# A change to a kernel

A Trainium2 kernel in Tile for eight cores. Each change is traced through the code before it is run; then its result is given, and at the end why.

## The inputs

From the reference program:

~~~python
D_MODEL = 1024
BATCH = 1
SEQ = 2048
DEPTH = 1
MIX_WIDTH = D_MODEL
CONV_WIDTH = MIX_WIDTH // 2
SGU_WIDTH = MIX_WIDTH - CONV_WIDTH
HEAD_DIM = 64
CONV_HEADS = CONV_WIDTH // HEAD_DIM
SGU_HEADS = SGU_WIDTH // HEAD_DIM
CONV_K = 3
CHUNK = 128
IN_COLS = 3 * CONV_WIDTH + 2 * SGU_WIDTH
D_FF = ((8 * D_MODEL // 3 + 255) // 256) * 256
N_MOD = 6
EPS = 1e-6
kernel_name = "hybrid_shortconv_chunked_sgu_adaln"
_first_inputs = setup_float32
_narrow_inputs = setup_float32
_drawn_inputs = setup_float32
def setup_float32(seed: int = 0) -> dict:
    key = jax.random.key(0)
    ks = jax.random.split(key, 20)
    f32 = jnp.float32
    nrm = lambda k, shape, scale: jax.random.normal(k, shape, f32) * scale
    gain = lambda k, shape: 1.0 + 0.02 * jax.random.normal(k, shape, f32)
    return {
        "x": nrm(ks[0], (BATCH, SEQ, D_MODEL), 1.0),
        "c": nrm(ks[1], (BATCH, D_MODEL), 1.0),
        "w_mod": nrm(ks[2], (DEPTH, D_MODEL, N_MOD * D_MODEL), D_MODEL ** -0.5),
        "b_mod": nrm(ks[3], (DEPTH, N_MOD * D_MODEL), 0.01),
        "norm_mix": gain(ks[4], (DEPTH, D_MODEL)),
        "w_in": nrm(ks[5], (DEPTH, D_MODEL, IN_COLS), D_MODEL ** -0.5),
        "conv_w": nrm(ks[6], (DEPTH, CONV_K, CONV_WIDTH), CONV_K ** -0.5),
        "v_norm": gain(ks[7], (DEPTH, SGU_WIDTH)),
        "w_s": nrm(ks[8], (DEPTH, SGU_HEADS, CHUNK, CHUNK), CHUNK ** -0.5),
        "b_s": gain(ks[9], (DEPTH, SGU_HEADS, CHUNK)),
        "out_norm_a": gain(ks[10], (DEPTH, CONV_WIDTH)),
        "out_norm_b": gain(ks[11], (DEPTH, SGU_WIDTH)),
        "w_out": nrm(ks[12], (DEPTH, MIX_WIDTH, D_MODEL), MIX_WIDTH ** -0.5),
        "norm_ffn": gain(ks[13], (DEPTH, D_MODEL)),
        "w_up": nrm(ks[14], (DEPTH, D_MODEL, 2 * D_FF), D_MODEL ** -0.5),
        "w_down": nrm(ks[15], (DEPTH, D_FF, D_MODEL), D_FF ** -0.5),
        "norm_final": gain(ks[16], (D_MODEL,)),
    }
def setup_float32(seed=0):
    import zlib
    import numpy as np
    out = dict(_first_inputs(seed))
    spreads = {}
    factors = {'b_mod': 3.433,
     'norm_mix': 3.884,
     'v_norm': 8.0,
     'b_s': 8.0,
     'out_norm_a': 7.032,
     'out_norm_b': 7.067,
     'norm_ffn': 4.388,
     'norm_final': 2.906}
    for name, (base, spread) in spreads.items():
        noise = np.random.default_rng([zlib.crc32(name.encode()), seed]).standard_normal(out[name].shape)
        drawn = base * np.exp(spread * noise) if base else spread * noise
        out[name] = __import__('jax').numpy.asarray(drawn.astype(out[name].dtype))
    for name, factor in factors.items():
        out[name] = (out[name] * factor).astype(out[name].dtype)
    return out
def setup_float32(seed=0):
    out = dict(_narrow_inputs(seed))
    wider = {'v_norm': 6.12, 'b_s': 4.27, 'out_norm_a': 3.33, 'out_norm_b': 3.36, 'norm_final': 3.24}
    for name, times in wider.items():
        mean = out[name].mean()
        out[name] = (mean + times * (out[name] - mean)).astype(out[name].dtype)
    return out
def setup_float32(seed=0):
    import zlib
    import numpy as np
    out = dict(_drawn_inputs(seed))
    spreads = {}
    factors = {}
    for name, (base, spread) in spreads.items():
        noise = np.random.default_rng([zlib.crc32(name.encode()), seed]).standard_normal(out[name].shape)
        drawn = base * np.exp(spread * noise) if base else spread * noise
        out[name] = __import__('jax').numpy.asarray(drawn.astype(out[name].dtype))
    for name, factor in factors.items():
        out[name] = (out[name] * factor).astype(out[name].dtype)
    return out
def setup_inputs():
    return {k: jnp.asarray(v).astype(jnp.bfloat16) for k, v in setup_float32(0).items()}
~~~

## The kernel

This version passes the check below.

~~~python
from contextlib import ExitStack
import numpy as np
import concourse.bass as bass
from concourse import mybir
from concourse.libnrt import PhysicalAddress
from concourse.replica_groups import get_dma_mask_from_physical, logical_to_physical_core_id
F32 = mybir.dt.float32
BF = mybir.dt.bfloat16
ALU = mybir.AluOpType
AF = mybir.ActivationFunctionType
ET = mybir.EngineType
D = 1024
R = 256
FF = 2816
NF = FF // 128
EPS = 1e-6
def input_shard_spec():
    eight = ("core_a", "core_b", "hbm")
    return {"c": (None, eight), "w_mod": (None, eight, None)}
def kernel(tc, ins, outs):
    with tc.manual_schedule(), ExitStack() as es:
        body(tc, ins, outs, es)
def body(tc, ins, outs, es):
    nc = tc.nc
    x = ins["x"][0]
    w_in, w_out = ins["w_in"][0], ins["w_out"][0]
    w_up, w_down = ins["w_up"][0], ins["w_down"][0]
    w_mod, b_mod = ins["w_mod"][0], ins["b_mod"][0]
    out = outs[0][0]
    V, S, G, T, SP = nc.vector, nc.scalar, nc.gpsimd, nc.tensor, nc.sync
    cnp = np.zeros((128, 256), np.float32)
    cnp[:, :128] = (np.arange(128)[:, None] % 64 == np.arange(128)[None, :] % 64)
    cnp[:, 128:] = (np.arange(128)[:, None] % 32 == np.arange(128)[None, :] % 32)
    cst_d = nc.inline_tensor(cnp, name="cst_tab")
    msk_d = nc.inline_tensor(
        (np.arange(8)[:, None] > 0).astype(np.float32) * np.ones((8, 128), np.float32), name="msk_tab"
    )
    gf_d = nc.dram_tensor("gf_row", [D], BF)
    cp = es.enter_context(tc.tile_pool(name="cst", bufs=1))
    wp = es.enter_context(tc.tile_pool(name="w", bufs=11))
    tp = es.enter_context(tc.tile_pool(name="tmp", bufs=3))
    pp = es.enter_context(tc.psum_pool(name="ps", bufs=6))
    ps2 = es.enter_context(tc.psum_pool(name="ps2", bufs=2))
    early = tc.tile_pool(name="early", bufs=1)
    ep = early.__enter__()
    def ps_tile(shape, dt, name):
        return pp.tile(shape, dt, tag="acc", name=name)
    def ps_small(shape, dt, name):
        return ps2.tile(shape, dt, tag="small", name=name)
    def after(later, earlier, why):
        tc.add_manual_dep(
            later.ins,
            earlier.ins.name,
            mybir.DependencyInfo(mybir.DependencyClass.Sync, mybir.DependencyReason.DATA),
            reason=why,
        )
    grp = [list(range(8))]
    ev1 = cp.tile([32, 512], BF, name="ev1")
    cc1 = ExitStack()
    cc = cc1.enter_context(tc.collective(replica_groups=grp, shared_outs=[ev1[:]], sems=1))
    cT = cp.tile([128, 1], BF, name="cT")
    SP.dma_start(cT[:], ins["c"][0].rearrange("(k p) -> p k", p=128), allow_slow_non_contiguous=True)
    wm1 = ep.tile([128, 2048], BF, name="wm1")
    SP.dma_start(wm1[:], w_mod[:, 0:2048])
    pid = SP.partition_id()
    row0 = pid * R
    xr = [ep.tile([128, D], BF, name=f"xr{b}") for b in range(2)]
    for b in range(2):
        SP.dma_start(xr[b][:], x[bass.ds(row0 + b * 128, 128), :])
    ident_b = cp.tile([128, 128], BF, name="identb")
    G.memset(ident_b[:], 0.0)
    G.affine_select(
        ident_b[:], ident_b[:], pattern=[[-1, 128]], compare_op=ALU.not_equal, fill=1.0, base=0, channel_multiplier=1
    )
    id32 = cp.tile([32, 8, 4], F32, name="id32")
    G.memset(id32[:], 0.0)
    G.affine_select(
        id32[:], id32[:], pattern=[[-4, 8], [-1, 4]], compare_op=ALU.not_equal, fill=1.0, base=0, channel_multiplier=1
    )
    warm = ep.tile([128, 512], BF, name="warm")
    V.memset(warm[:], 1.0)
    def pe_warm(n, name):
        wps = ps_small([128, 512], F32, name)
        for _ in range(n):
            T.matmul(wps[:], warm[:, 0:128], warm[:], start=True, stop=True)
    halff = cp.tile([128, 2], F32, name="halff")
    V.memset(halff[:], -0.5)
    onesc = cp.tile([128, 1], BF, name="onesc")
    V.memset(onesc[:], 1.0)
    def powm(dst, src):
        G.tensor_tensor(dst, src, halff[: dst.shape[0], : dst.shape[1]], ALU.pow)
    w_loads = []
    def throttled(ins_):
        if len(w_loads) >= 2:
            after(ins_, w_loads[-2], "keep the DMA queues short")
        w_loads.append(ins_)
    def wload(view, kk, name, split=1):
        t = wp.tile([128, 4096], BF, tag="w8", name=name)
        n = view.shape[1] * view.shape[2]
        tv = t[:, :n].rearrange("p (k c) -> p k c", k=kk)
        if split == 1:
            throttled(SP.dma_start(tv, view))
        return tv
    wiv = w_in.rearrange("(k p) c -> p k c", p=128)
    wov = w_out.rearrange("(k p) c -> p k c", p=128)
    wuv = w_up.rearrange("(k p) c -> p k c", p=128)
    wdv = w_down.rearrange("(k p) c -> p k c", p=128)
    wi_v = wload(wiv[:, :, 2048:2560], 8, "wi_v", split=2)
    vrA = ep.tile([56, 128], BF, name="vrA")
    SP.dma_start(vrA[0:48, :], b_mod.rearrange("(k p) -> k p", p=128))
    SP.dma_start(vrA[48:56, :], ins["norm_mix"].rearrange("o (k p) -> (o k) p", p=128))
    SP.dma_start(wi_v[:, 0:2, :], wiv[:, 0:2, 2048:2560])
    dmy = tp.tile([1, 2], F32, tag="dmy", name="dmy")
    S.activation(dmy[:], halff[0:1, :], AF.Gelu_apprx_tanh)
    cth = ep.tile([128, 1], F32, name="cth")
    S.activation(cth[:], cT[:], AF.Tanh, scale=0.5)
    chx = cp.tile([128, 1], F32, name="chx")
    V.tensor_scalar(chx[:], cT[:], 0.5, None, ALU.mult)
    cact = cp.tile([128, 1], BF, name="cact")
    V.scalar_tensor_tensor(cact[:], cth[:], 1.0, chx[:], ALU.add, ALU.mult)
    def matvec(dst, wm, base):
        for g in range(4):
            T.matmul(
                dst[32 * g : 32 * g + 32, :],
                cact[:, 0:1].to_broadcast([128, 32]),
                wm[:, base[g] : base[g] + 512],
                start=True,
                stop=True,
                tile_position=(0, 32 * g),
                skip_group_check=True,
            )
    sel4 = cp.tile([32, 4], BF, name="sel4")
    selr = cp.tile([32, 4], F32, name="selr")
    V.tensor_reduce(selr[:], id32[:].rearrange("p r g -> p g r"), mybir.AxisListType.X, ALU.add)
    V.tensor_copy(sel4[:], selr[:])
    def ev_gather(dst, ev, ntile, start):
        for q in range(ntile):
            T.matmul(
                dst[:, q, :], ev[:, q * 128 : (q + 1) * 128], sel4[:],
                start=start and q == 0, stop=True, skip_group_check=True,
            )
    ssx = cp.tile([128, 2, 2], F32, name="ssx")
    mpx = cp.tile([128, 2], F32, name="mpx")
    mex = cp.tile([128, 2], F32, name="mex")
    rx = cp.tile([128, 2], F32, name="rx")
    xn = [ep.tile([128, D], BF, name=f"xn{b}") for b in range(2)]
    xrp = [ps_tile([128, 8, 128], BF, f"xrp{b}") for b in range(2)]
    xnp = [[ps_tile([128, 4, 128], BF, f"xnp{b}{e}") for e in range(2)] for b in range(2)]
    xT = ep.tile([128, 8, R], BF, name="xT")
    def tr_xr(b):
        for k in range(8):
            T.transpose(xrp[b][:, k, :], xr[b][:, k * 128 : (k + 1) * 128], ident_b[:])
    def tr_xn(b):
        for k in range(8):
            T.transpose(xnp[b][k % 2][:, k // 2, :], xn[b][:, k * 128 : (k + 1) * 128], ident_b[:])
    def x_sq(b):
        XS = 384 if b == 0 else 640
        scr = tp.tile([128, D], BF, tag="scr", name=f"scr{b}")
        S.activation(scr[:, 0:XS], xr[b][:, 0:XS], AF.Square, accum_out=ssx[:, b, 0:1])
        V.scalar_tensor_tensor(
            scr[:, XS:D], xr[b][:, XS:D], 1.0, xr[b][:, XS:D], ALU.mult, ALU.mult, accum_out=ssx[:, b, 1:2]
        )
    def x_mean_pow(b):
        V.tensor_scalar(mpx[:, b : b + 1], ssx[:, b, 1:2], 1.0 / D, EPS, ALU.mult, ALU.add)
        V.scalar_tensor_tensor(
            mex[:, b : b + 1], ssx[:, b, 0:1], 1.0 / D, mpx[:, b : b + 1], ALU.mult, ALU.add
        )
        powm(rx[:, b : b + 1], mex[:, b : b + 1])
    def x_norm(b):
        V.tensor_scalar(xn[b][:], xr[b][:], rx[:, b : b + 1], None, ALU.mult)
    pe_warm(7, "warm0")
    m1p = ps_small([128, 512], F32, "m1p")
    matvec(m1p, wm1, [0, 512, 1024, 1536])
    m1 = cp.tile([128, 512], BF, name="m1")
    m1c = S.activation(m1[:], m1p[:], AF.Copy)
    inc = cc.remote_dma_broadcast_einops(ev1[:], m1[0:128:32, :], remote_sem=cc.sems[0], repeat="R p f -> S (R p) f")
    cc.wait_inc(cc.sems[0], inc, acquire=[ev1[:]])
    x_sq(0)
    x_mean_pow(0)
    for k0, k1 in ((2, 4), (4, 8)):
        l1 = SP.dma_start(wi_v[:, k0:k1, :], wiv[:, k0:k1, 2048:2560])
        after(l1, m1c, "the broadcast goes first")
    w_loads.append(l1)
    wi_u = wload(wiv[:, :, 1536:2048], 8, "wi_u")
    x_sq(1)
    tr_xr(0)
    pe_warm(3, "warm1")
    vtA = cp.tile([128, 56], F32, name="vtA")
    vpA = ps_small([128, 56], BF, "vpA")
    msp = ps_small([128, 4, 4], F32, "msp")
    T.transpose(vpA[:], vrA[:], ident_b[0:56, 0:56])
    for q in range(4):
        T.matmul(
            msp[:, q, :], vrA[0:16, :], ident_b[0:16, q:16:4], start=q == 0, stop=False, skip_group_check=True
        )
    tr_xr(1)
    x_norm(0)
    x_mean_pow(1)
    V.tensor_copy(vtA[:], vpA[:])
    nmT = vtA[:, 48:56]
    ev_gather(msp, ev1, 4, False)
    tr_xn(0)
    S.activation(xT[:, :, 0:128], xrp[0][:], AF.Copy)
    tri = cp.tile([128, 128], BF, name="tri")
    G.memset(tri[:], 1.0)
    G.affine_select(tri[:], tri[:], pattern=[[1, 128]], compare_op=ALU.is_ge, fill=0.0, base=0, channel_multiplier=-1)
    xh = ep.tile([2, D], BF, name="xh")
    prev = SP.snap((pid + 7) % 8)
    SP.dma_start(xh[:], x.rearrange("(r s) d -> r s d", s=R)[bass.ds(prev, 1), R - 2 : R, :].squeeze(0))
    mskt = cp.tile([128, 1], F32, name="mskt")
    SP.dma_start(mskt[:], msk_d[bass.ds(pid, 1), :].rearrange("a p -> p a"))
    wsr = ep.tile([128, 8, 128], BF, name="wsr")
    throttled(SP.dma_start(wsr[:], ins["w_s"][0].rearrange("h i j -> i h j")))
    vrB = ep.tile([32, 128], BF, name="vrB")
    SP.dma_start(vrB[0:8, :], ins["norm_ffn"].rearrange("o (k p) -> (o k) p", p=128))
    SP.dma_start(vrB[8:12, :], ins["out_norm_a"].rearrange("o (k p) -> (o k) p", p=128))
    SP.dma_start(vrB[12:16, :], ins["out_norm_b"].rearrange("o (k p) -> (o k) p", p=128))
    SP.dma_start(vrB[16:20, :], ins["v_norm"].rearrange("o (k p) -> (o k) p", p=128))
    SP.dma_start(vrB[20:32, :], ins["conv_w"][0].rearrange("j (k p) -> (j k) p", p=128))
    wi_c = wload(wiv[:, :, 512:1024], 8, "wi_c")
    bsb = cp.tile([128, 4, 128], BF, name="bsb")
    bsv = ins["b_s"][0].rearrange("(t two) i -> two t i", two=2)
    for two in range(2):
        SP.dma_start(bsb[64 * two : 64 * two + 64, :, :], bsv[two : two + 1].broadcast_to([64, 4, 128]))
    cst = cp.tile([128, 256], F32, name="cstt")
    SP.dma_start(cst[:], cst_d[:, :])
    ssel = {64: cst[:, 0:128], 32: cst[:, 128:256]}
    wi_h = wload(wiv[:, :, 1024:1536], 8, "wi_h")
    wm2 = ep.tile([128, 4096], BF, name="wm2")
    throttled(SP.dma_start(wm2[:], w_mod[:, 2048:6144]))
    wi_b = wload(wiv[:, :, 0:512], 8, "wi_b")
    wo_t = [None, None]
    for half in (1, 0):
        wo_t[half] = wload(wov[:, 4 * half : 4 * half + 4, :], 4, f"wo{half}")
    wu_t = []
    for g0 in range(0, 12, 4):
        wu_t.append(
            (
                wload(wuv[:, :, g0 * 128 : (g0 + 4) * 128], 8, f"wg{g0}"),
                wload(wuv[:, :, FF + g0 * 128 : FF + (g0 + 4) * 128], 8, f"wu{g0}"),
            )
        )
    nfb2 = cp.tile([128, 512], BF, name="nfb2")
    nfb4 = cp.tile([128, 256], BF, name="nfb4")
    s_m = cp.tile([128, 8], F32, name="s_m")
    V.scalar_tensor_tensor(
        s_m[:].rearrange("p (g q) -> p g q", g=2), msp[:, :, 2:4].rearrange("p q g -> p g q"), 1.0,
        nmT.rearrange("p (g q) -> p g q", g=2), ALU.add, ALU.mult,
    )
    sh_t = cp.tile([128, 8], F32, name="sh_m")
    V.tensor_copy(sh_t[:].rearrange("p (g q) -> p g q", g=2), msp[:, :, 0:2].rearrange("p q g -> p g q"))
    sh_m = sh_t[:, 0:8]
    hT = ep.tile([128, 8, R + 2], BF, name="hT")
    vn = ep.tile([128, 2, 512], BF, name="vn")
    ssv = cp.tile([128, 2], F32, name="ssv")
    pv = [ps_tile([128, 512], F32, f"pv{b}") for b in range(2)]
    def h_col(b, k):
        cb = slice(2 + b * 128, 130 + b * 128)
        src = xnp[b][k % 2][:, k // 2, :]
        if k % 2 == 1:
            S.activation(hT[:, k, cb], src, AF.Identity, scale=s_m[:, k : k + 1], bias=sh_m[:, k : k + 1])
        else:
            V.tensor_scalar(hT[:, k, cb], src, s_m[:, k : k + 1], sh_m[:, k : k + 1], ALU.mult, ALU.add)
    def v_mm(b, k):
        T.matmul(
            pv[b][:], hT[:, k, 2 + b * 128 : 130 + b * 128], wi_v[:, k, :], start=k == 0, stop=k == 7
        )
    for k in range(8):
        h_col(0, k)
        if k == 2:
            x_norm(1)
        v_mm(0, k)
        if k == 3:
            tr_xn(1)
    S.activation(xT[:, :, 128:256], xrp[1][:], AF.Copy)
    for k in range(8):
        h_col(1, k)
    scrh = tp.tile([128, D], BF, tag="scr", name="scrh")
    ssh = cp.tile([2, 1], F32, name="ssh")
    V.scalar_tensor_tensor(scrh[0:2, :], xh[:], 1.0, xh[:], ALU.mult, ALU.mult, accum_out=ssh[:])
    meh = cp.tile([2, 1], F32, name="meh")
    V.tensor_scalar(meh[:], ssh[:], 1.0 / D, EPS, ALU.mult, ALU.add)
    rh = cp.tile([2, 1], F32, name="rh")
    powm(rh[:], meh[:])
    xhn = ep.tile([2, D], BF, name="xhn")
    V.tensor_scalar(xhn[:], xh[:], rh[:, 0:1], None, ALU.mult)
    for k in range(8):
        v_mm(1, k)
    cc1.close()
    ev2 = ep.tile([32, 1024], BF, name="ev2")
    cc2 = ExitStack()
    cc = cc2.enter_context(tc.collective(replica_groups=grp, shared_outs=[ev2[:]], sems=1))
    vg = []
    for b in range(2):
        vgt = tp.tile([128, 512], BF, tag="vg", name=f"vg{b}")
        S.activation(vgt[:], pv[b][:], AF.Gelu_apprx_tanh)
        vg.append(vgt)
        sq = tp.tile([128, 512], BF, tag="vsq", name=f"vsq{b}")
        S.activation(sq[:], vg[b][:], AF.Square, accum_out=ssv[:, b : b + 1])
    wsT = ep.tile([128, 8, 128], BF, name="wsT")
    wsp = ps_tile([128, 8, 128], BF, "wsp")
    gu = ep.tile([128, 4, R], BF, name="gu")
    def u_tile(t):
        pu = ps_tile([128, R], F32, f"pu{t}")
        for k in range(8):
            T.matmul(pu[:], wi_u[:, k, t * 128 : (t + 1) * 128], hT[:, k, 2:], start=k == 0, stop=k == 7)
        return pu
    pus = [u_tile(0)]
    for h in range(8):
        T.transpose(wsp[:, h, :], wsr[:, h, :], ident_b[:])
    V.tensor_tensor(wsT[:], wsp[:], tri[:].unsqueeze(1).to_broadcast([128, 8, 128]), ALU.mult)
    mev = cp.tile([128, 2], F32, name="mev")
    V.tensor_scalar(mev[:], ssv[:], 1.0 / 512, EPS, ALU.mult, ALU.add)
    rv = cp.tile([128, 2], F32, name="rv")
    powm(rv[:], mev[:])
    pus.append(u_tile(1))
    ph = ps_small([128, 8, 2], BF, "xhp")
    for k in range(8):
        T.transpose(ph[:, k, :], xhn[:, k * 128 : (k + 1) * 128], ident_b[0:2, 0:2])
    t1 = cp.tile([128, 8, 2], F32, name="hh1")
    V.tensor_tensor(t1[:], ph[:], s_m[:].unsqueeze(2).to_broadcast([128, 8, 2]), ALU.mult)
    t2 = cp.tile([128, 8, 2], F32, name="hh2")
    V.tensor_tensor(t2[:], t1[:], sh_m.unsqueeze(2).to_broadcast([128, 8, 2]), ALU.add)
    V.tensor_scalar(hT[:, :, 0:2], t2[:], mskt[:, 0:1], None, ALU.mult)
    vpB = ps_small([128, 32], BF, "vpB")
    T.transpose(vpB[:], vrB[:], ident_b[0:32, 0:32])
    vt = cp.tile([128, 32], F32, name="vt")
    V.tensor_copy(vt[:], vpB[:])
    nfT, gaT, gbT, gvT = vt[:, 0:8], vt[:, 8:12], vt[:, 12:16], vt[:, 16:20]
    def cwT(j, k):
        return vt[:, 20 + j * 4 + k : 21 + j * 4 + k]
    for b in range(2):
        V.tensor_scalar(vn[:, b, :], vg[b][:], rv[:, b : b + 1], None, ALU.mult)
    pus.append(u_tile(2))
    pus.append(u_tile(3))
    for t in range(4):
        S.activation(gu[:, t, :], pus[t][:], AF.Gelu_apprx_tanh)
    S.activation(dmy[:], halff[0:1, :], AF.Silu)
    yb = ep.tile([128, 4, R], BF, name="yb")
    ya = ep.tile([128, 4, R], BF, name="ya")
    cv = ep.tile([128, 4, R], BF, name="cv")
    yn = ep.tile([128, 8, R], BF, name="yn")
    css, sqb, czs = [], [], []
    def mix(t):
        pm = ps_tile([128, 2, 128], F32, f"pm{t}")
        for b in range(2):
            for hh in range(2):
                T.matmul(
                    pm[64 * hh : 64 * hh + 64, b, :],
                    vn[:, b, t * 128 + 64 * hh : t * 128 + 64 * hh + 64],
                    wsT[:, 2 * t + hh, :],
                    start=b == 0,
                    stop=b == 1,
                    tile_position=(0, 64 * hh),
                    skip_group_check=True,
                )
        tm = tp.tile([128, 2, 128], BF, tag="tm", name=f"tm{t}")
        V.scalar_tensor_tensor(
            tm[:], pm[:], gvT[:, t : t + 1], bsb[:, t : t + 1, :].to_broadcast([128, 2, 128]), ALU.mult, ALU.add
        )
        G.tensor_tensor(yb[:, t, :], tm[:].rearrange("p b i -> p (b i)"), gu[:, t, :], ALU.mult)
    def sq_yb(t):
        sq = tp.tile([128, R], BF, tag="ysq", bufs=4, name=f"ysqb{t}")
        S.activation(sq[:], yb[:, t, :], AF.Square)
        sqb.append(sq)
    def c_tile(t):
        pc = ps_tile([128, R + 2], F32, f"pc{t}")
        for k in range(8):
            T.matmul(pc[:], wi_c[:, k, t * 128 : (t + 1) * 128], hT[:, k, :], start=k == 0, stop=k == 7)
        cs = tp.tile([128, R + 2], BF, tag="cs", bufs=4, name=f"cs{t}")
        S.activation(cs[:], pc[:], AF.Copy)
        css.append(cs)
    def h_tile(t):
        phh = ps_tile([128, R + 2], F32, f"phc{t}")
        for k in range(8):
            T.matmul(phh[:], wi_h[:, k, t * 128 : (t + 1) * 128], hT[:, k, :], start=k == 0, stop=k == 7)
        z = tp.tile([128, R + 2], BF, tag="z", name=f"z{t}")
        V.tensor_tensor(z[:], phh[:], css[t][:], ALU.mult)
        c0 = tp.tile([128, R], F32, tag="c0", name=f"c0{t}")
        S.activation(c0[:], z[:, 0:R], AF.Copy, scale=cwT(0, t))
        c1 = tp.tile([128, R], F32, tag="c1", name=f"c1{t}")
        if t == 3:
            V.scalar_tensor_tensor(c1[:], z[:, 1 : R + 1], cwT(1, t), c0[:], ALU.mult, ALU.add)
            c01 = c1
        else:
            S.activation(c1[:], z[:, 1 : R + 1], AF.Copy, scale=cwT(1, t))
            c01 = tp.tile([128, R], F32, tag="c01", name=f"c01{t}")
            G.tensor_tensor(c01[:], c0[:], c1[:], ALU.add)
        czs.append((z, c01))
    def conv_tail(t):
        z, c01 = czs[t]
        V.scalar_tensor_tensor(cv[:, t, :], z[:, 2 : R + 2], cwT(2, t), c01[:], ALU.mult, ALU.add)
    c_tile(0)
    c_tile(1)
    for t in range(4):
        mix(t)
    c_tile(2)
    sq_yb(0)
    c_tile(3)
    for t in range(1, 4):
        sq_yb(t)
    h_tile(0)
    h_tile(1)
    m2 = ep.tile([128, 1024], BF, name="m2")
    for hf in range(2):
        m2p = ps_tile([128, 512], F32, f"m2p{hf}")
        matvec(m2p, wm2, [g * 1024 + hf * 512 for g in range(4)])
        if hf == 0:
            V.tensor_copy(m2[:, hf * 512 : hf * 512 + 512], m2p[:])
        else:
            S.activation(m2[:, hf * 512 : hf * 512 + 512], m2p[:], AF.Copy)
    inc = cc.remote_dma_broadcast_einops(ev2[:], m2[0:128:32, :], remote_sem=cc.sems[0], repeat="R p f -> S (R p) f")
    cc.wait_inc(cc.sems[0], inc, acquire=[ev2[:]])
    cc2.close()
    spb = ps_small([128, 2], F32, "ssyb")
    for b in range(2):
        for t in range(4):
            T.matmul(spb[:, b : b + 1], sqb[t][:, b * 128 : (b + 1) * 128], onesc[:], start=t == 0, stop=t == 3)
    meb = cp.tile([128, 2], F32, name="meyb")
    V.tensor_scalar(meb[:], spb[:], 1.0 / 512, EPS, ALU.mult, ALU.add)
    rrb = cp.tile([128, 2], BF, name="ryb")
    powm(rrb[:], meb[:])
    conv_tail(0)
    h_tile(2)
    conv_tail(1)
    h_tile(3)
    bpb = []
    def yb_bcast():
        bpb.append(ps_small([128, R], BF, "rbypb"))
        for b in range(2):
            T.transpose(bpb[0][:, b * 128 : (b + 1) * 128], rrb[:, b : b + 1].to_broadcast([128, 128]), ident_b[:])
    def yn_b(t):
        V.scalar_tensor_tensor(yn[:, 4 + t, :], yb[:, t, :], gbT[:, t : t + 1], bpb[0][:], ALU.mult, ALU.mult)
    halves = [slice(0, 128), slice(128, 256)]
    rra = [cp.tile([128, 1], BF, name=f"rya{b}") for b in range(2)]
    sqa = [[], []]
    def b_pair(b, q, mid=None):
        rs = halves[b]
        pb = ps_tile([128, 2, 128], F32, f"pb{b}{q}")
        for i in range(2):
            t = 2 * q + i
            if i == 1 and mid is not None:
                mid()
            for k in range(8):
                T.matmul(
                    pb[:, i, :], wi_b[:, k, t * 128 : (t + 1) * 128], hT[:, k, 2 + b * 128 : 130 + b * 128],
                    start=(k == 0 and i == 0), stop=k == 7, skip_group_check=True,
                )
        V.tensor_tensor(ya[:, 2 * q : 2 * q + 2, rs], pb[:], cv[:, 2 * q : 2 * q + 2, rs], ALU.mult)
        sq = tp.tile([128, 2, 128], BF, tag="yaq", bufs=4, name=f"yaq{b}{q}")
        S.activation(sq[:], ya[:, 2 * q : 2 * q + 2, rs], AF.Square)
        sqa[b].append(sq)
    def a_stat(b):
        sp = ps_small([128, 1], F32, f"ssya{b}")
        for t in range(4):
            T.matmul(sp[:], sqa[b][t // 2][:, t % 2, :], onesc[:], start=t == 0, stop=t == 3)
        me = cp.tile([128, 1], F32, name=f"meya{b}")
        V.tensor_scalar(me[:], sp[:], 1.0 / 512, EPS, ALU.mult, ALU.add)
        powm(rra[b][:], me[:])
    bpa = [None, None]
    def a_bcast(b):
        bpa[b] = ps_small([128, 128], BF, f"rbya{b}")
        T.transpose(bpa[b][:], rra[b][:, 0:1].to_broadcast([128, 128]), ident_b[:])
    def a_norm(b, ts=range(4)):
        rs = halves[b]
        for t in ts:
            V.scalar_tensor_tensor(yn[:, t, rs], ya[:, t, rs], gaT[:, t : t + 1], bpa[b][:], ALU.mult, ALU.mult)
    conv_tail(2)
    b_pair(0, 0)
    conv_tail(3)
    yb_bcast()
    yn_b(0)
    b_pair(0, 1)
    yn_b(1)
    b_pair(1, 0)
    yn_b(2)
    m2t = ps_small([128, 8, 4], F32, "m2t")
    def mid():
        ev_gather(m2t, ev2, 8, True)
        yn_b(3)
    b_pair(1, 1, mid)
    a_stat(0)
    mod2 = cp.tile([128, 32], F32, name="mod2")
    V.tensor_tensor(
        mod2[:].rearrange("p (g q) -> p g q", g=4), m2t[:].rearrange("p q g -> p g q"),
        vtA[:, 16:48].rearrange("p (g q) -> p g q", g=4), ALU.add,
    )
    gmT, shf = mod2[:, 0:8], mod2[:, 8:16]
    s_f = cp.tile([128, 8], F32, name="s_f")
    V.scalar_tensor_tensor(s_f[:], mod2[:, 16:24], 1.0, nfT, ALU.add, ALU.mult)
    gfT = cp.tile([128, 8], BF, name="gfT")
    V.tensor_copy(gfT[:], mod2[:, 24:32])
    gfb = cp.tile([128, D], BF, name="gfb")
    S.dma_start(gf_d[:].rearrange("(k p) -> p k", p=128), gfT[:], allow_slow_non_contiguous=True)
    x1T = cp.tile([128, 8, R], BF, name="x1T")
    h2T = cp.tile([128, 8, R], BF, name="h2T")
    bank = [[0, 0, 1, 1, 2, 2, 3, 3], [0, 0, 1, 1, 2, 2, 3, 3]]
    slot = [[0, 1, 0, 1, 0, 1, 0, 1], [0, 1, 0, 1, 0, 1, 0, 1]]
    po = [[None] * 4, [None] * 4]
    r1 = [cp.tile([128, 1], BF, name=f"r1{b}") for b in range(2)]
    sq1 = [[], []]
    def o_yb(b, cs_):
        for c in cs_:
            bk = bank[b][c]
            if po[b][bk] is None:
                po[b][bk] = ps_tile([128, bank[b].count(bk), 128], F32, f"po{b}{bk}")
            for k in range(4):
                T.matmul(
                    po[b][bk][:, slot[b][c], :], wo_t[1][:, k, c * 128 : (c + 1) * 128], yn[:, 4 + k, halves[b]],
                    start=(slot[b][c] == 0 and k == 0), stop=False, skip_group_check=True,
                )
    def o_ya(b, cs_):
        rs = halves[b]
        for c in cs_:
            dst = po[b][bank[b][c]][:, slot[b][c], :]
            for k in range(4):
                T.matmul(
                    dst, wo_t[0][:, k, c * 128 : (c + 1) * 128], yn[:, k, rs],
                    start=False, stop=k == 3, skip_group_check=True,
                )
    def x1_tile(b, c):
        rs = halves[b]
        V.scalar_tensor_tensor(
            x1T[:, c, rs], po[b][bank[b][c]][:, slot[b][c], :], gmT[:, c : c + 1], xT[:, c, rs], ALU.mult, ALU.add
        )
        if c % 2 == 1:
            sq = tp.tile([128, 2, 128], BF, tag="xsq", bufs=8, name=f"xsq{b}{c}")
            S.activation(sq[:], x1T[:, c - 1 : c + 1, rs], AF.Square)
            sq1[b].append(sq)
    def x1_stat(b):
        sp = ps_small([128, 1], F32, f"ssx1{b}")
        for q in range(4):
            for i in range(2):
                T.matmul(sp[:], sq1[b][q][:, i, :], onesc[:], start=(q == 0 and i == 0), stop=(q == 3 and i == 1))
        me = cp.tile([128, 1], F32, name=f"me1{b}")
        V.tensor_scalar(me[:], sp[:], 1.0 / D, EPS, ALU.mult, ALU.add)
        powm(r1[b][:], me[:])
    bp1 = [None, None]
    def x1_bcast(b):
        bp1[b] = ps_small([128, 128], BF, f"rb1p{b}")
        T.transpose(bp1[b][:], r1[b][:, 0:1].to_broadcast([128, 128]), ident_b[:])
    def h2_half(b):
        rs = halves[b]
        rbs = tp.tile([128, 128], BF, tag="rbs", bufs=2, name=f"rbs{b}")
        V.tensor_copy(rbs[:], bp1[b][:])
        xqs = []
        for q in range(4):
            xq = tp.tile([128, 2, 128], BF, tag="xq", bufs=4, name=f"xq{b}{q}")
            V.tensor_tensor(
                xq[:], x1T[:, 2 * q : 2 * q + 2, rs], rbs[:].unsqueeze(1).to_broadcast([128, 2, 128]), ALU.mult
            )
            xqs.append(xq)
        for c in range(8):
            src, dst = xqs[c // 2][:, c % 2, :], h2T[:, c, rs]
            if c in (1, 3, 5):
                S.activation(dst, src, AF.Identity, scale=s_f[:, c : c + 1], bias=shf[:, c : c + 1])
            else:
                eng = G if c in (4, 6) else V
                eng.tensor_scalar(dst, src, s_f[:, c : c + 1], shf[:, c : c + 1], ALU.mult, ALU.add)
    o_yb(0, range(0, 2))
    a_bcast(0)
    a_norm(0)
    o_yb(0, range(2, 6))
    a_stat(1)
    o_yb(0, range(6, 8))
    o_ya(0, range(0, 4))
    for c in range(4):
        x1_tile(0, c)
    a_bcast(1)
    o_ya(0, range(4, 8))
    for c in range(4, 8):
        x1_tile(0, c)
    a_norm(1, range(0, 3))
    o_yb(1, range(0, 5))
    x1_stat(0)
    a_norm(1, range(3, 4))
    o_yb(1, range(5, 8))
    o_ya(1, range(0, 1))
    x1_bcast(0)
    h2_half(0)
    o_ya(1, range(1, 3))
    o_ya(1, range(3, 8))
    for c in range(8):
        x1_tile(1, c)
    act = None
    def ffn_mm(j, pgu, rs, parts=(0, 1)):
        cs = slice((j % 4) * 128, (j % 4) * 128 + 128)
        for i in parts:
            w = wu_t[j // 4][i]
            for k in range(8):
                T.matmul(pgu[:, i, rs], w[:, k, cs], h2T[:, k, rs], start=k == 0, stop=k == 7)
    def ffn_act(j, pgu, rs, n):
        sg = tp.tile([128, R], BF, tag="sg", name=f"sg{j}_{n}")
        S.activation(sg[:, rs], pgu[:, 0, rs], AF.Silu)
        V.tensor_tensor(act[:, j, rs], pgu[:, 1, rs], sg[:, rs], ALU.mult)
    full = slice(0, 256)
    NSPLIT = 6
    pgs = [ps_tile([128, 2, R], F32, f"pgu{j}") for j in range(NSPLIT)]
    ffn_mm(0, pgs[0], halves[0])
    ffn_mm(1, pgs[1], halves[0])
    ffn_mm(2, pgs[2], halves[0])
    x1_stat(1)
    ffn_mm(3, pgs[3], halves[0])
    x1_bcast(1)
    h2_half(1)
    ffn_mm(4, pgs[4], halves[0])
    ffn_mm(5, pgs[5], halves[0])
    for j in range(NSPLIT):
        ffn_mm(j, pgs[j], halves[1])
    early.__exit__(None, None, None)
    lp = es.enter_context(tc.tile_pool(name="late", bufs=1, reuse_waits="tile"))
    act = lp.tile([128, NF, R], BF, name="act")
    for j in range(NSPLIT):
        ffn_act(j, pgs[j], full, 0)
    S.dma_start(gfb[:], gf_d[:].rearrange("(o d) -> o d", o=1).broadcast_to([128, D]))
    nfv = ins["norm_final"].rearrange("(o d) -> o d", o=1)
    for two in range(2):
        SP.dma_start(nfb2[64 * two : 64 * two + 64, :], nfv[:, two * 512 : two * 512 + 512].broadcast_to([64, 512]))
    for g in range(4):
        SP.dma_start(nfb4[32 * g : 32 * g + 32, :], nfv[:, g * 256 : g * 256 + 256].broadcast_to([32, 256]))
    for g0 in range(12, NF, 4):
        n = min(4, NF - g0)
        wu_t.append(
            (
                wload(wuv[:, :, g0 * 128 : (g0 + n) * 128], 8, f"wg{g0}"),
                wload(wuv[:, :, FF + g0 * 128 : FF + (g0 + n) * 128], 8, f"wu{g0}"),
            )
        )
    wd_t = []
    for g0 in range(0, NF, 4):
        n = min(4, NF - g0)
        wd_t.append(wload(wdv[:, g0 : g0 + n, :], n, f"wd{g0}"))
    pieces = [(64, 0), (64, 64), (64, 128), (32, 192), (32, 224)]
    recv = [lp.tile([128, 8, D * n // 128], BF, name=f"recv{i}") for i, (n, _) in enumerate(pieces)]
    def wd_scale(j):
        if j < NF:
            V.tensor_tensor(wd_t[j // 4][:, j % 4, :], wd_t[j // 4][:, j % 4, :], gfb[:], ALU.mult)
    for j in range(NSPLIT, NF):
        pgu = ps_tile([128, 2, R], F32, f"pgu{j}")
        ffn_mm(j, pgu, full)
        ffn_act(j, pgu, full, 0)
        if j >= 14:
            wd_scale(2 * (j - 14))
            wd_scale(2 * (j - 14) + 1)
    for j in range(16, NF):
        wd_scale(j)
    cc = es.enter_context(tc.collective(replica_groups=grp, shared_outs=[r_[:] for r_ in recv], sems=len(pieces)))
    def send(i):
        n, r0 = pieces[i]
        ng = 128 // n
        opv = out.rearrange("(r s p) (g f) -> s g p r f", r=8, p=n, g=ng)[r0 // n]
        engs = [SP, S] if i == len(pieces) - 1 else [SP]
        for arm in tc.SwitchCoreId([ET.Pool] + [e.engine for e in engs], n=128):
            me = arm.logical % 8
            dst = logical_to_physical_core_id(arm.logical - me, arm.node_id_4)
            if me != 0:
                pa = PhysicalAddress.from_phys(dst, node_id=arm.node_id_4)
                cc.remote_dma(
                    recv[i][:, me, :],
                    recv[i][:, 0, :],
                    remote_sem=cc.sems[i],
                    pid=pa.pnc,
                    routing_id=pa.rid,
                    dma_engine_mask=get_dma_mask_from_physical(arm.pa.phys, dst),
                )
            else:
                total = 0
                for r in range(1, 8):
                    src = logical_to_physical_core_id(arm.logical + r, arm.node_id_4)
                    total += bin(get_dma_mask_from_physical(src, dst)).count("1")
                cc.wait_entry_barrier(synchronizes=[recv[i][:]])
                cc.wait_inc(cc.sems[i], total, acquire=[recv[i][:]])
                for g in range(ng):
                    engs[g % len(engs)].dma_start(opv[g], recv[i][n * g : n * g + n])
    nfg = {64: nfb2, 32: nfb4}
    def piece_mm(i):
        n, r0 = pieces[i]
        ng, w = 128 // n, D * n // 128
        rows = slice(r0, r0 + n)
        pd_ = ps_tile([128, w], F32, f"pdp{i}")
        for c in range(w // 128):
            for g in range(ng):
                T.matmul(
                    pd_[n * g : n * g + n, c * 128 : (c + 1) * 128], x1T[:, g * w // 128 + c, rows], ident_b[:],
                    start=c == 0, stop=False, tile_position=(0, n * g), skip_group_check=True,
                )
        for j in range(NF):
            for g in range(ng):
                T.matmul(
                    pd_[n * g : n * g + n, :], act[:, j, rows], wd_t[j // 4][:, j % 4, g * w : g * w + w],
                    start=False, stop=j == NF - 1, tile_position=(0, n * g), skip_group_check=True,
                )
            if j == 6 and i > 0:
                piece_out(i - 1)
        sq = tp.tile([128, w], BF, tag="vsq", name=f"fsqp{i}")
        ssp = cp.tile([128, 1], F32, name=f"ssp{i}")
        S.activation(sq[:], pd_[:], AF.Square, accum_out=ssp[:])
        held[i] = (pd_, ssp)
    held = {}
    epst = cp.tile([128, 1], F32, name="epst")
    V.memset(epst[:], EPS)
    S.activation(dmy[:], halff[0:1, :], AF.Sqrt, scale=-1.0)
    def piece_out(i):
        n, r0 = pieces[i]
        ng, w = 128 // n, D * n // 128
        pd_, ssp = held[i]
        sst = ps_small([128, 1], F32, f"sst{i}")
        for g in range(ng):
            T.matmul(
                sst[n * g : n * g + n, :], ssel[n][:, 0:n], ssp[:], start=True, stop=True,
                tile_position=(0, n * g), skip_group_check=True,
            )
        rms = cp.tile([128, 1], F32, name=f"rms{i}")
        S.activation(rms[:], sst[:], AF.Sqrt, scale=1.0 / D, bias=epst[:, 0:1])
        rr = cp.tile([128, 1], F32, name=f"rfp{i}")
        V.reciprocal(rr[:], rms[:])
        V.scalar_tensor_tensor(recv[i][:, 0, :], pd_[:], rr[:, 0:1], nfg[n][:], ALU.mult, ALU.mult)
        send(i)
    for i in range(len(pieces)):
        piece_mm(i)
    piece_out(len(pieces) - 1)
~~~

## The check

Each version is built for the chip and then run in the instruction-level simulator with its race detector on. The run must end, and the outputs must be finite and agree with the reference within bounds. A version can fail by a data race, a semaphore race, a deadlock, NaN or inf, wrong values, a read of memory that it has not written, or a refusal by the build. The simulator fills memory that was never written with NaN and refuses most reads of bytes that still belong to an earlier tile. Tile gives a tile its slot at its first write; tiles of one tag take their slots in the order in which the code first writes them, while other ready work may be reordered; a deadlock over slots is found when the kernel is built.

## Change 1, to the kernel above

~~~diff
--- before.py
+++ after.py
@@ -210,7 +210,7 @@
     mskt = cp.tile([128, 1], F32, name="mskt")
     SP.dma_start(mskt[:], msk_d[bass.ds(pid, 1), :].rearrange("a p -> p a"))
     wsr = ep.tile([128, 8, 128], BF, name="wsr")
-    throttled(SP.dma_start(wsr[:], ins["w_s"][0].rearrange("h i j -> i h j")))
+    throttled(SP.dma_start(wsr[:], ins["w_s"][0].rearrange("h (a e) j -> (h a) e j", e=8)))
     vrB = ep.tile([32, 128], BF, name="vrB")
     SP.dma_start(vrB[0:8, :], ins["norm_ffn"].rearrange("o (k p) -> (o k) p", p=128))
     SP.dma_start(vrB[8:12, :], ins["out_norm_a"].rearrange("o (k p) -> (o k) p", p=128))
@@ -223,7 +223,6 @@
     for two in range(2):
         SP.dma_start(bsb[64 * two : 64 * two + 64, :, :], bsv[two : two + 1].broadcast_to([64, 4, 128]))
     cst = cp.tile([128, 256], F32, name="cstt")
-    SP.dma_start(cst[:], cst_d[:, :])
     ssel = {64: cst[:, 0:128], 32: cst[:, 128:256]}
     wi_h = wload(wiv[:, :, 1024:1536], 8, "wi_h")
     wm2 = ep.tile([128, 4096], BF, name="wm2")
@@ -308,7 +307,10 @@
     pus = [u_tile(0)]
     for h in range(8):
         T.transpose(wsp[:, h, :], wsr[:, h, :], ident_b[:])
-    V.tensor_tensor(wsT[:], wsp[:], tri[:].unsqueeze(1).to_broadcast([128, 8, 128]), ALU.mult)
+    V.tensor_tensor(
+        wsT[:].rearrange("j h (a e) -> j e h a", e=8), wsp[:].rearrange("j e (h a) -> j e h a", h=8),
+        tri[:].rearrange("j (a e) -> j e a", e=8).unsqueeze(2).to_broadcast([128, 8, 8, 16]), ALU.mult,
+    )
     mev = cp.tile([128, 2], F32, name="mev")
     V.tensor_scalar(mev[:], ssv[:], 1.0 / 512, EPS, ALU.mult, ALU.add)
     rv = cp.tile([128, 2], F32, name="rv")
@@ -434,14 +436,14 @@
     halves = [slice(0, 128), slice(128, 256)]
     rra = [cp.tile([128, 1], BF, name=f"rya{b}") for b in range(2)]
     sqa = [[], []]
-    def b_pair(b, q, mid=None):
+    def b_pair(b, q, mid=None, mid_k=0):
         rs = halves[b]
         pb = ps_tile([128, 2, 128], F32, f"pb{b}{q}")
         for i in range(2):
             t = 2 * q + i
-            if i == 1 and mid is not None:
-                mid()
             for k in range(8):
+                if i == 1 and k == mid_k and mid is not None:
+                    mid()
                 T.matmul(
                     pb[:, i, :], wi_b[:, k, t * 128 : (t + 1) * 128], hT[:, k, 2 + b * 128 : 130 + b * 128],
                     start=(k == 0 and i == 0), stop=k == 7, skip_group_check=True,
@@ -472,14 +474,13 @@
     yn_b(0)
     b_pair(0, 1)
     yn_b(1)
-    b_pair(1, 0)
+    m2t = ps_tile([128, 8, 4], F32, "m2t")
+    b_pair(1, 0, lambda: ev_gather(m2t, ev2, 8, True))
     yn_b(2)
-    m2t = ps_small([128, 8, 4], F32, "m2t")
     def mid():
-        ev_gather(m2t, ev2, 8, True)
+        a_stat(0)
         yn_b(3)
-    b_pair(1, 1, mid)
-    a_stat(0)
+    b_pair(1, 1, mid, 4)
     mod2 = cp.tile([128, 32], F32, name="mod2")
     V.tensor_tensor(
         mod2[:].rearrange("p (g q) -> p g q", g=4), m2t[:].rearrange("p q g -> p g q"),
@@ -613,6 +614,7 @@
     for j in range(NSPLIT):
         ffn_act(j, pgs[j], full, 0)
     S.dma_start(gfb[:], gf_d[:].rearrange("(o d) -> o d", o=1).broadcast_to([128, D]))
+    SP.dma_start(cst[:], cst_d[:, :])
     nfv = ins["norm_final"].rearrange("(o d) -> o d", o=1)
     for two in range(2):
         SP.dma_start(nfb2[64 * two : 64 * two + 64, :], nfv[:, two * 512 : two * 512 + 512].broadcast_to([64, 512]))
~~~

### Trace

1. Hunks in order.
 (a) The `wsr` load: the source view becomes `"h (a e) j -> (h a) e j"`, with the same tile `[128, 8, 128]` in `ep` and still throttled.
 (b) The `cst` load leaves its early place on SP.
 (c) The `wsT` product now has permuted views of `wsT`, `wsp` (tag `acc`) and `tri`, each `[128, 8, 8, 16]`.
 (d) `b_pair` gains `mid_k=0`, and the callback moves inside the k loop.
 (e) `m2t` moves from tag `small` (2 banks) to tag `acc` (6 banks), `ev_gather` moves into `b_pair(1, 0)`, and `a_stat(0)` runs inside `b_pair(1, 1)` at i=1, k=4, before `yn_b(3)`.
 (f) The `cst` load reappears on SP after the `gfb` load.

2. Hunk (a). `w_s[0]` is [8, 128, 128] with steps 16384, 128, 1. With e=8, a runs over 16 at step 1024, and h steps 16384 = 16·1024, so `(h a)` is one dim of 128 at step 1024. Each partition p = 16h + a takes 8·128 contiguous elements: `wsr[16h+a, e, j] = w_s[h, 8a+e, j]`. First: p=0, e=0 is h 0, i 0. Middle: p=37, e=3 is h=2, a=5, i=43. Last: p=127, e=7 is h=7, a=15, i=127. The destination steps partitions only through dim 0. All 128 partitions are written, in bounds.

3. Transposes. `for h in range(8): T.transpose(wsp[:, h, :], wsr[:, h, :], ident_b[:])` now runs over e in effect: `wsp[j, e, 16h+a] = w_s[h, 8a+e, j]`. Does the loop name matter? Both extents are 8, so all of `wsp` is written. Each output is 128 bf16 elements at unit step, starting at a multiple of 256 bytes, so each pair is an aligned word as the Trainium skill's PSUM page wants. The total is 2048 bytes, one bank. Later transposes clear bits, but nothing accumulates there.

4. Hunk (c), values. The output view `wsT "j h (a e) -> j e h a"` at (j, e, h, a) is `wsT[j, h, 8a+e]`. The first input is `wsp[j, e, 16h+a] = w_s[h, 8a+e, j]`. The mask view `"j (a e) -> j e a"` with `unsqueeze(2)` is [128, 8, 1, 16], broadcast over h to [128, 8, 8, 16], and gives `tri[j, 8a+e]`. So `wsT[j, h, i] = w_s[h, i, j]·tri[j, i]`. Check e=3, h=2, a=5: `wsT[j,2,43]`, `wsp[j,3,37]`, `tri[j,43]`; they agree. The old line gave the same. The output covers 8·8·16 = 1024 distinct elements, so `mix` finds all of `wsT[:, 2 * t + hh, :]`.

5. Hunk (c), legality. Free steps: output (1, 128, 8), wsp (128, 16, 1), tri (1, 0, 8). Are three free dims too many for a tensor-tensor instruction? The Trainium skill's page on Vector scalar operands calls its layout three 3-D patterns, and its SBUF page says that the partition is in the start address and the channel count, not in the step/count pairs. Three free dims therefore fit. One input is PSUM and the other SBUF, which keeps the limit of one PSUM tensor. The output is SBUF, so the narrow-write rule does not apply. The stride costs only speed.

6. Hunks (b) and (f). Who reads `cst`? `ssel = {64: cst[:, 0:128], 32: cst[:, 128:256]}` only builds views; the sole reader is `ssel[n][:, 0:n]` in `piece_out`, first called from `piece_mm(1)` at j=6. The load at (f) is written earlier in the program, so the read has a tracked writer of all 128×256 fp32 elements. Could the later first write collide with the closed `early` pool or with `late`? `cst` belongs to `cp`, like `nfb2` and `nfb4`, whose first writes also stand there; `cp` was entered first and stays open. The load reads only an inline constant and waits for no compute. It never entered `w_loads`, so throttling indices are unchanged.

7. Hunk (d). With `mid_k=0`, the callback comes before the k=0 matmul of i=1, as before. For `b_pair(1, 0, lambda...)` that point falls between the two halves of `pb10`. The lambda uses `m2t`, defined a line earlier. `mid` refers to `a_stat` and `yn_b`, both defined above.

8. Accumulation bits. `ev_gather(m2t, ev2, 8, True)` has start only at q=0, clearing the bank of `m2t`. Is that the bank of `pb10`? Two live tiles of tag `acc` hold different slots, one bank each, so `pb10` keeps its bits; its i=1 matmuls have start False and overwrite cleared columns, as before. In `b_pair(1, 1)`, `a_stat(0)` interrupts `pb11` after k=3: its start clears the `ssya0` bank in `ps2`. The k=4..7 matmuls then add to the partial sum. The bits are cleared per bank × quadrant, so nothing is lost.

9. Slots of tag `small`. Write order is now `ssyb`, `rbypb`, `ssya0`, `rbya0`, `ssya1`, `rbya1`, `ssx10`, `rb1p0`, `ssx11`, `rb1p1`. Suspicion: does `ssya0`, now ahead of `yn_b(3)`, need the bank of `rbypb`, which `yn_b(3)` still reads? That would be a cycle, since on Vector the mean `me` of `a_stat` stands before `yn_b(3)`. With `m2t` gone from this tag, `ssya0` follows by two `ssyb`, whose last reader is the `meb` tensor_scalar, far earlier. `rbya0` needs a bank that `ssya0` or `rbypb` frees; `a_bcast(0)` comes after `mid`. `ssya1` can take the other of those two banks (`ssya0` is read by `me`, `rbypb` by `yn_b(3)`). `rbya1` follows `rbya0`, and `a_norm(0)` precedes `a_bcast(1)`. `rb1p0` needs a bank that `ssx10` or `rbya1` frees, and both the `me` of `x1_stat(0)` and `a_norm(1, range(3, 4))` precede `x1_bcast(0)`. `rb1p1` follows `rb1p0`, read in `h2_half(0)`. No cycle.

10. Slots of tag `acc`. First-write order: m2p0, m2p1, phc2, phc3, pb00, pb01, pb10, m2t, pb11, po00..po03, po10..po13, pgu0..5. Six back:
 - m2t waits for m2p1 (the Scalar copy into `m2`) and pb11 for phc2 (the `z` product).
 - po00 waits for phc3, po01 for pb00, po02 for pb01, po03 for pb10 (the `ya` product).
 - - po10 and po11 wait for m2t (the `mod2` add, written before the first `o_yb`) and pb11, in one order or the other.
 - - po12 waits for po00 and po13 for po01, whose `x1_tile(0, c)` come before `o_yb(1, ...)`.
 - pgu0 waits for po02, pgu1 for po03, pgu2..5 for po10..po13; all `x1_tile(1, c)` precede `ffn_mm`.
 Every release is earlier in the program than the write that needs it.

11. Collective. The gather needs `ev2` one `b_pair` sooner. Can the PE stop before producing what a peer awaits? `m2p` matmuls and the broadcast precede it on every core, and `cc.wait_inc(..., acquire=[ev2[:]])` with `cc2.close()` stands earlier too. The read stays behind the acquire, and `ev2` is in the still-open `ep`.

12. Operands of the moved `a_stat(0)`. It reads `sqa[0][0]` and `sqa[0][1]`, appended by `b_pair(0, 0)` and `b_pair(0, 1)`; that list is full. Tag `yaq` has 4 buffers for 4 tiles, so none is reused. Pool computes `rra[0]`, read by `a_bcast(0)` later. `yn_b(3)` still finishes before `o_yb(0, ...)` through tracked dependencies.

13. Weighing. No fault was found. The riskiest access is `ssya0` taking a `ps2` bank while `rbypb` is still to be read; moving `m2t = ps_tile(...)` out of that tag closes it. Second is the permuted `wsT` product, closed by the index match of step 4 and the three-dim count of step 5. The remaining doubt is the builder's view of that pattern. The forecast is a pass.

Verdict before the run: it passes the check (chance of passing: 91 in 100).

### Result

The version passed the check.

## Why change 1 passed

A near version deadlocked:

~~~text
concourse.bass_interp.DeadlockException: Deadlock detected!
Tile ssya0_715 (needed by I-716, InstMatmult from kernel.py::458) is waiting for a slot of tag 'small' of pool 'ps2' (bufs=2); all of that tag's slots are held by m2t_697, rbypb_651.
Tile wg16_1232 (needed by I-1233, InstDMACopy from kernel.py::102) is waiting for a slot of tag 'w8' of pool 'w' (bufs=11); all of that tag's slots are held by wg0_281, wg12_1228, wg4_285, wg8_289, wi_b_275, wo0_279, wo1_277, wu0_283, wu12_1230, wu4_287, wu8_291.
If the tiles on a line above must be live at the same time, raise bufs= for their tag or give some of them another tag.
[cut]
~~~

From that version to this one:

~~~diff
--- before.py
+++ after.py
@@ -437,12 +437,12 @@
     rra = [cp.tile([128, 1], BF, name=f"rya{b}") for b in range(2)]
     sqa = [[], []]
-    def b_pair(b, q, mid=None):
+    def b_pair(b, q, mid=None, mid_k=0):
         rs = halves[b]
         pb = ps_tile([128, 2, 128], F32, f"pb{b}{q}")
         for i in range(2):
             t = 2 * q + i
-            if i == 1 and mid is not None:
-                mid()
             for k in range(8):
+                if i == 1 and k == mid_k and mid is not None:
+                    mid()
                 T.matmul(
                     pb[:, i, :], wi_b[:, k, t * 128 : (t + 1) * 128], hT[:, k, 2 + b * 128 : 130 + b * 128],
@@ -475,12 +475,11 @@
     b_pair(0, 1)
     yn_b(1)
-    b_pair(1, 0)
+    m2t = ps_tile([128, 8, 4], F32, "m2t")
+    b_pair(1, 0, lambda: ev_gather(m2t, ev2, 8, True))
     yn_b(2)
-    m2t = ps_small([128, 8, 4], F32, "m2t")
     def mid():
-        ev_gather(m2t, ev2, 8, True)
         a_stat(0)
         yn_b(3)
-    b_pair(1, 1, mid)
+    b_pair(1, 1, mid, 4)
     mod2 = cp.tile([128, 32], F32, name="mod2")
     V.tensor_tensor(
~~~

The weakest place is `a_stat(0)` standing before `yn_b(3)` in `mid()`. Its `ssya0` tile needs one of the two `ps2` slots of tag `small`, while `rbypb` is still to be read by `yn_b(3)`. The line that keeps this right is `m2t = ps_tile([128, 8, 4], F32, "m2t")`. The order of the tag is then `ssyb`, `rbypb`, `ssya0`, and `ssya0` takes the slot of `ssyb`, last read by the `meb` operation.

The near version had `m2t = ps_small(...)` gathered first in `mid()`, giving `ssyb`, `rbypb`, `m2t`, `ssya0`. Its message lists both slots as held by `m2t_697, rbypb_651`. On Vector the `me` operation of `a_stat(0)`, which needs `ssya0`, is written ahead of both releasing reads, `yn_b(3)` and the `mod2` addition, so neither slot is freed. The `wg16_1232` line is likely a consequence: PE stops and all 11 `w8` slots stay held.

The starting kernel also had `m2t` in `small`, but `a_stat(0)` came after `b_pair(1, 1, mid)`, so `yn_b(3)` freed `rbypb` first.

In `acc`, `m2t` follows six tiles behind `m2p1`, and `po10` behind `m2t`; both releases are written earlier. The deciding rule comes from the message and the check's text: a tile waits for a slot of its tag until an earlier holder is released.

The trace in hindsight. The forecast was right, and for the right cause. Step 9 decided it: it asked whether `ssya0` would need the bank of `rbypb`, named the Vector order that would close the cycle, and closed it with `m2t` gone from the tag. The near version's message confirms exactly that cycle. Step 10's conclusion on the six `acc` slots holds, from `m2t` behind `m2p1` to `pgu2..5` behind `po10..po13`. Step 4's index match holds at e=3, h=2, a=5.



The pass settles step 13's doubt about the builder's view of the permuted `wsT` product, and that the late `cst` load is in time for the simulator. It settles nothing about a chip.

To carry over. When a statistic is moved ahead of the last reader of a PSUM tile in the same two-slot tag, list that tag's first writes and the releasing reads in engine order. Under `tc.manual_schedule()`, a third tile still live in the tag closes a cycle if its releasing read too stands behind the statistic's read on the same engine, and giving that tile another tag calls for the same count there.
